# A change to a kernel

A Trainium2 kernel in raw Bass. Each change is traced through the code before it is run; then its result is given, and at the end why.

## The inputs

From the reference program:

~~~python
D_MODEL = 1024
BATCH = 1
SEQ = 256
DEPTH = 2
N_MIXERS = 4
PLE_DIM = 256
EPS = 1e-6
DSA_PATTERNS = ((128, 1), (512, 4), (2048, 16))
DSA_GROUPS = len(DSA_PATTERNS)
DSA_HEADS = 8
DSA_HEAD_DIM = D_MODEL // DSA_HEADS
DSA_IN = DSA_GROUPS * 3 * DSA_HEADS * DSA_HEAD_DIM
MLA_HEADS = D_MODEL // 64
MLA_Q_LORA = D_MODEL // 4
MLA_KV_LORA = D_MODEL // 8
MLA_NOPE = 64
MLA_ROPE = 32
MLA_V = 64
MLA_IN = MLA_Q_LORA + MLA_KV_LORA + MLA_ROPE
MLA_THETA = 10000.0
Q_BLOCK = 128
RET_HEADS = D_MODEL // 256
RET_QK = 256
RET_V = 512
RET_IN = RET_HEADS * (2 * RET_QK + 2 * RET_V)
RET_CHUNK = 128
RET_THETA = 10000.0
SSD_D_INNER = 2 * D_MODEL
SSD_HEAD_DIM = 64
SSD_HEADS = SSD_D_INNER // SSD_HEAD_DIM
SSD_GROUPS = 4
SSD_HEADS_PER_GROUP = SSD_HEADS // SSD_GROUPS
SSD_STATE = 128
SSD_CONV = 4
SSD_CONV_DIM = SSD_D_INNER + 2 * SSD_GROUPS * SSD_STATE
SSD_IN = SSD_D_INNER + SSD_CONV_DIM + SSD_HEADS
SSD_CHUNK = 128
MOE_GROUPS = 4
MOE_EXPERTS_PER_GROUP = 8
~~~

The reference program's inputs, by name, type and shape:

~~~text
x: float32 [1, 256, 1024]
p: float32 [2, 1, 256, 256]
norm_mix: float32 [2, 1024]
norm_moe: float32 [2, 1024]
norm_ple: float32 [2, 1024]
norm_final: float32 [1024]
dsa_w_in: float32 [1024, 9216]
dsa_w_out: float32 [1024, 1024]
mla_w_in: float32 [1024, 416]
mla_q_norm: float32 [256]
mla_w_qb: float32 [256, 1536]
mla_kv_norm: float32 [128]
mla_w_kvb: float32 [128, 2048]
mla_w_out: float32 [1024, 1024]
ret_w_in: float32 [1024, 6144]
ret_gn_w: float32 [2048]
ret_w_out: float32 [2048, 1024]
ssd_w_in: float32 [1024, 5152]
ssd_conv_w: float32 [4, 3072]
ssd_conv_b: float32 [3072]
ssd_dt_bias: float32 [32]
ssd_A_log: float32 [32]
ssd_D: float32 [32]
ssd_norm_w: float32 [2048]
ssd_w_out: float32 [2048, 1024]
moe_w_group: float32 [2, 1024, 4]
moe_b_group: float32 [2, 4]
moe_w_expert: float32 [2, 1024, 32]
moe_b_expert: float32 [2, 32]
moe_w_gate: float32 [2, 32, 1024, 512]
moe_w_up: float32 [2, 32, 1024, 512]
moe_w_down: float32 [2, 32, 512, 1024]
ple_w: float32 [2, 256, 1024]
ple_w_gate: float32 [2, 1024, 1024]
~~~

## The kernel

This version passes the check below. Parts that the changes do not touch are left out, as marked.

~~~python
from contextlib import ExitStack
import numpy as np
import concourse.bass as bass
from concourse import mybir
F32 = mybir.dt.float32
F32R = mybir.dt.float32r
I32 = mybir.dt.int32
U32 = mybir.dt.uint32
ALU = mybir.AluOpType
ACT = mybir.ActivationFunctionType
AX = mybir.AxisListType
P = 128
T = 256
TC = T // P
D = 1024
KD = D // P
EPS = 1e-6
BIG = 1.0e30
GROUPS, HEADS, DH = 3, 8, 128
# ... lines 20 to 27 left out
NG, EPG, NE, FF = 4, 8, 32, 512
NR = NG + NE
CW = 32
CAP = 32
GE = P // CW
NGRP = NE // GE
NSLOT = (NGRP + 1) * P
BODY = 8
ITERS = NE // BODY
PLE = 256
RING = 8
# ... lines 39 to 44 stand in the diff
V_TILE = KD * GROUPS * DH
HEAD_AREA = GROUPS * QK_TILE + V_TILE
HI_V = 0
HI_QK = HI_V + V_TILE
# ... lines 49 to 52 left out
class Tiles:
    DSA_OUT = 0
    MOE = [DSA_OUT + 2, 0]
    PLE = [MOE[0] + 3 * NE, 0]
    MLA = PLE[0] + 2
    MLA_OUT = MLA + 3
    MOE[1] = MLA_OUT + 2
    PLE[1] = MOE[1] + 3 * NE
    N = PLE[1] + 2
# ... lines 62 to 77 left out
    def used(t):
# ... lines 79 to 82 left out
        if Tiles.MLA_OUT <= t < Tiles.MOE[1]:
            return "mix_out", 3 * TC + 1 + t - Tiles.MLA_OUT
        l = 1 if t >= Tiles.MOE[1] else 0
# ... lines 86 to 92 stand in the diff
C_EID = C_SLOT + NGRP
C_GID = C_EID + NE
C_COS = C_GID + NE
C_SIN = C_COS + TC * HALF
C_END = C_SIN + TC * HALF
SCALED = {0: 0, 1: 1, 3: 2, 4: 3, 6: 4}
# ... lines 99 to 129 left out
class Link:
    def __init__(self, eng, sem):
        self.eng, self.sem, self.n, self.base = eng, sem, 0, 0
    def __call__(self, ins):
        self.n += 1
        ins.then_inc(self.sem, 1)
        self.eng.wait_ge(self.sem, self.base + self.n)
    def enter(self, it, per):
        self.base, self.before, self.per = it * per, self.n, per
# ... lines 139 to 141 left out
def build(nc, x, out, consts, distances, gains, routers, rows, p_t, dsa_w_in, dsa_w_out, mla_w_in, mla_w_qb,
          mla_w_kvb, mla_w_out, moe_w_gate, moe_w_up, moe_w_down, ple_w, ple_w_gate):
    ctx = ExitStack()
    with ctx:
# ... lines 146 to 148 left out
        def S(name):
            if name not in sems:
                sems[name] = ctx.enter_context(nc.semaphore(name))
            return sems[name]
        def sb_at(name, shape):
            at = -(-nc.sbuf_base // 32) * 32
# ... lines 155 to 158 left out
        x_sb = sb("x_sb", [P, TC, D])
# ... lines 160 to 163 left out
        small = sb("small", [P, 256])
# ... lines 165 to 168 left out
        ps = ctx.enter_context(nc.psum_tensor("ps", [P, 8, 512], F32))
# ... lines 170 to 182 left out
        def tile(t, k, n, at=0):
# ... lines 184 to 194 left out
        a_dist = scratch(8960, GROUPS, 2 * P)
# ... lines 196 to 211 left out
        hT_hi = one_pass("hT_hi", hs_at, 0, TC, KD, P)
        hT_lo = one_pass("hT_lo", hT_at, 0, KD, T)
# ... lines 214 to 230 left out
        e_wide_d = scratch(0, FF // P, D)
        e_y = scratch(4352, D)
# ... lines 233 to 245 left out
        e_pT = scratch(8712, PLE // P, T)
        p_w = scratch(9224, TC, D)
        g_hi = [one_pass(f"g_hi_{n}", scr_at, 4096 * n, KD, 512) for n in range(2)]
        g_lo = [[one_pass(f"g_lo_{l}_{n}", ring_at, SLOT * Tiles.slot(Tiles.PLE[l] + n), KD, 512) for n in range(2)]
# ... lines 250 to 252 left out
        p_sig = scratch(0, TC, D)
        r_w = scratch(12544, KD, NR)
        r_b = scratch(12544 + KD * NR, 2 * NR)
        junk_d, junk_a = [scratch(1024 * c, 512) for c in range(TC)], [scratch(1024 * c + 512, 512) for c in range(TC)]
# ... lines 257 to 262 stand in the diff
        m_ss = part(small, 12, TC, 2)
        m_rs = part(small, 16, TC, 2)
        m_mx = part(small, 20, 2, 2)
        m_nmx = [part(small, 200 + 4 * j, 2, 2) for j in range(3)]
        m_den = [part(small, 212 + 4 * j, 2, 2) for j in range(3)]
        gp8 = part(small, 40, TC, 8)
        gm8 = part(small, 56, TC, 8)
        ev8 = part(small, 72, TC, 8)
        ngm = small[:, 88:90]
        gsum = small[:, 90:92]
        eg4 = small[:, 92:96]
        gif = small[:, 96:98]
        ef = part(small, 98, TC, 2)
        dif = small[:, 102:104]
        rr = part(small, 104, TC, 2)
        fits = part(small, 108, TC, 2)
        wgt = part(small, 112, TC, 2)
        wov = part(small, 116, TC, 2)
        slot_of = part(small, 120, TC, 2)
        cmax = small[:, 124:125]
        w_in = part(small, 128, TC, 2)
        den1 = small[:, 132:134]
        ones = small[:, 136:137]
# ... lines 286 to 288 left out
        def bank(b, *dims):
            v = ps[:, b, :]
            return v if not dims else part(v, 0, *dims)
        junk_pd, junk_pa = [bank(4 + 2 * c) for c in range(TC)], [bank(5 + 2 * c) for c in range(TC)]
# ... lines 293 to 300 left out
        def _(sp):
            def wait_free(t, more=0):
                if Tiles.free(t) is not None:
                    sem, value = Tiles.free(t)
                    sp.wait_ge(S(sem), value + more)
            def load(t, src, k, n):
                wait_free(t)
                sp.dma_start(tile(t, k, n), src).then_inc(landed[Tiles.slot(t)], 16)
            def load_head(par, h, before=None):
                for g in range(GROUPS):
                    if before is not None:
                        sp.wait_ge(S("qk_ready"), GROUPS * before + g + 1)
# ... lines 313 to 317 left out
                if before is not None:
                    sp.wait_ge(S("v_ready"), TC * before + TC)
# ... lines 320 to 323 left out
            for c in range(TC):
                sp.dma_start(x_sb[:, c, :], x[0, c * P:(c + 1) * P, :]).then_inc(S(f"x_in_{c}"), 16)
                if c == 0:
                    sp.dma_start(cst[:, C_ID:C_LOW], consts[:, C_ID:C_LOW]).then_inc(S("ident_in"), 16)
# ... lines 328 to 345 left out
            def load_experts(l):
                for n in range(RING):
                    load_expert_tile(l, n)
                sp.wait_ge(S("scattered"), (NGRP + 1) * l + 1)
                sp.dma_start(x_sb[:, :, :], ple_w[l].rearrange("(k p) n -> p k n", p=P)).then_inc(S("p_in"), 16)
                with sp.Fori(0, ITERS - 1) as it:
# ... lines 352 to 355 left out
            def load_ple(l):
                for n in range(2):
                    load(Tiles.PLE[l] + n, ple_gate_v[l][n], KD, 512)
            def load_overflow(l):
                sp.wait_ge(S("flag_ready"), l + 1)
                count = sp.value_load(flag[0:1, l:l + 1], min_val=0, max_val=T)
                with sp.If(count > CAP):
                    sp.wait_ge(S("scattered"), (NGRP + 1) * (l + 1))
                    sp.sem_inc(S(f"o_down{l}"), 1)
                    with sp.Fori(0, NE) as e:
                        for j in range(3):
                            if j == 0:
                                sp.wait_ge(S(f"o_down{l}"), e + 1)
                            else:
                                sp.wait_ge(S(f"o_gate{l}" if j == 1 else f"o_up{l}"), TC * e + TC)
                            wide = (moe_w_gate, moe_w_up)[j % 2][l, bass.ds(e, 1), :, :]
                            sp.dma_start(e_wide_d if j == 2 else e_wide, expert_weights(l, e, j) if j == 2 else
# ... lines 373 to 380 left out
            for n in range(2):
                load(Tiles.MLA_OUT + n, mla_out_v[n], KD, 512)
            load_experts(1)
# ... lines 384 to 392 stand in the diff
            pool.memset(gp8, -BIG).then_inc(S("fills"), 1)
# ... lines 394 to 400 stand in the diff
                    pool.wait_ge(S("logits_ready"), TC)
                pool.dma_start(r_w, routers[l].rearrange("p (k n) -> p k n", k=KD)).then_inc(S("router_in"), 16)
                pool.wait_ge(S("router_in"), 16 * (l + 1))
# ... lines 404 to 410 left out
                if l == 1:
                    pool.dma_start(f_gain, rows[0:1, 2 * NR:2 * NR + D].partition_broadcast(P)
                                   ).then_inc(S("f_gain_in"), 16)
        def proj_bank(par, n):
            return ((GROUPS + TC) * par + n) % 2
        def wait_x(eng, i, c, n):
            if i == 0:
                eng.wait_ge(S(f"x_in_{c}"), 16)
            else:
                at = 2 * c + n if i in (1, 4) else 2 * n + c
                eng.wait_ge(S("x_added"), 4 * {1: 0, 3: 1, 4: 2, 6: 3}[i] + at + 1)
        @block.scalar
        def _(act):
            def table(func):
                at = next(spare)
                act.activation(small[0:1, at:at + 1], ones[0:1, :], func)
            def square(i, c):
                wait_x(act, i, c, 1)
                act.activation((junk_a if i in (0, 1, 4) else junk_pa)[c], x_sb[:, c, 512:D], ACT.Square, accum_out=ss[:, c, 1:2]).then_inc(S("sq_a"), 1)
            def scale(i, c):
                act.activation(hs[:, c, 4:8, :], x_sb[:, c, :].rearrange("p (t k) -> p k t", k=KD)[:, 4:8, :],
                               ACT.Copy, scale=rstd[:, c:c + 1]).then_inc(S("hs_a"), 1)
            def norm_chunk(i, c):
                square(i, c)
                act.wait_ge(S("var_ready"), TC * i + c + 1)
                act.activation(root[:, c:c + 1], root[:, c:c + 1], ACT.Sqrt, scale=1.0 / D).then_inc(S("root_ready"), 1)
                if i < 6:
                    act.wait_ge(S("rstd_ready"), TC * i + c + 1)
                    scale(i, c)
            def norm_aside(l, c):
                i = 3 * l + 1
                square(i, c)
                act.wait_ge(S("var_ready"), TC * i + c + 1)
                act.activation(root[:, c:c + 1], root[:, c:c + 1], ACT.Sqrt, scale=1.0 / D).then_inc(S("root_ready"), 1)
                act.wait_ge(S("hT_turned"), 4 * i + 2 * c + 2)
                act.copy(hT[:, 4:8, c * P:(c + 1) * P], bank(5 + 2 * c, 4, P)).then_inc(S("xT_copied_a"), 1)
                act.wait_ge(S("rstd_ready"), TC * i + c + 1)
# ... lines 448 to 465 left out
            def attend(h):
# ... lines 467 to 469 left out
                act.activation(s0, s0, ACT.Exp, bias=a_nmx[:, 0:1], scale=DSA_SCALE,
                               accum_out=a_den[:, 0:1]).then_inc(S("e_ready"), 1)
                act.activation(s1, s1, ACT.Exp, bias=a_nmx[:, 1:2], scale=DSA_SCALE,
                               accum_out=a_den[:, 1:2]).then_inc(S("e_ready"), 1)
# ... lines 474 to 506 left out
            for c in range(TC):
                act.wait_ge(S("hT_ready"), 2 * c + 2)
                act.copy(hT_hi[:, c, :, :], hT[:, :, c * P:(c + 1) * P]).then_inc(S("hT_high"), 1)
# ... lines 510 to 532 left out
            def experts(l):
                for c in range(TC):
                    act.wait_ge(S("ngm_ready"), 2 * l + c + 1)
                    act.activation(eg4, r_lg[:, c, 0:NG], ACT.Exp, bias=ngm[:, c:c + 1],
                                   accum_out=gsum[:, c:c + 1]).then_inc(S("gsum_ready"), 1)
# ... lines 538 to 541 left out
                with act.Fori(0, ITERS) as it:
                    for i in range(BODY):
# ... lines 544 to 550 left out
                        for q in (2, 3):
                            ins = act.copy(e_y[CW * (i % GE):CW * (i % GE) + CW, T * q:T * q + T],
                                           bank(6)[CW * q:CW * q + CW, 0:T])
                        ins.then_inc(S("y_copied_a"), 1)
                        if i == GE:
                            act.wait_ge(S("pw_ready"), ITERS * l + it + 1)
                            act.copy(p_w[:, :, bass.ds(T * it, T)], bank(7, TC, T)).then_inc(S("pw_copied"), 1)
                act.wait_ge(S("flag_ready"), l + 1)
                count = act.value_load(flag[0:1, l:l + 1], min_val=0, max_val=T)
                with act.If(count > CAP):
                    with act.Fori(0, NE) as e:
                        for c in range(TC):
                            act.wait_ge(S(f"o_gate{l}"), TC * e + c + 1)
# ... lines 564 to 569 stand in the diff
                def high_gate(n, ks):
                    t = Tiles.PLE[l] + n
                    wait_tile(act, t)
                    for k in ks:
                        act.activation(g_hi[n][:, k, :], tile(t, KD, 512)[:, k, :], ACT.Copy,
                                       scale=gain[:, k:k + 1]).then_inc(S("g_high"), 1)
                def take_x(c):
# ... lines 577 to 583 stand in the diff
                high_gate(0, range(EARLY))
                take_x(0)
                high_gate(0, range(EARLY, KD))
                take_x(1)
                for c in range(TC):
                    for b in range(2):
                        act.wait_ge(S("hT_turned"), 4 * i + 2 * c + b + 1)
                        act.copy(hT_hi[:, c, 4 * b:4 * b + 4, :], bank(4 + 2 * c + b, 4, P)).then_inc(S("hT_high"), 1)
                high_gate(1, range(KD))
                table(ACT.Sqrt)
                act.wait_ge(S("var_ready"), TC * i + TC)
                act.activation(root, root, ACT.Sqrt, scale=1.0 / D).then_inc(S("root_ready"), TC)
                table(ACT.Sigmoid)
                act.wait_ge(S("rstd_ready"), TC * i + TC)
# ... lines 598 to 607 stand in the diff
            experts(0)
            ple(0)
            for c in range(TC):
                act.wait_ge(S("lat_ready"), c + 1)
                for j, (a, b) in enumerate(((0, QL), (QL, QL + KVL))):
                    ins = act.activation(p_w[:, c, a:b], bank(c)[:, a:b], ACT.Square, accum_out=m_ss[:, c, j:j + 1])
                ins.then_inc(S("lat_sq"), 1)
                act.wait_ge(S("lat_var"), c + 1)
                act.activation(m_rs[:, c, :], m_ss[:, c, :], ACT.Sqrt).then_inc(S("lat_root"), 1)
# ... lines 617 to 624 left out
            def m_exps(j):
                act.wait_ge(S("m_nmx"), j + 1)
                for h2 in range(2):
                    for c, (a, b) in enumerate(((0, P), (P, 3 * P))):
                        ins = act.activation(m_s[j % 3][:, h2, a:b], m_s[j % 3][:, h2, a:b], ACT.Exp,
                                             bias=m_nmx[j % 3][:, c, h2:h2 + 1], scale=MLA_SCALE,
                                             accum_out=m_den[j % 3][:, c, h2:h2 + 1])
                ins.then_inc(S("m_exp"), 1)
# ... lines 633 to 655 left out
        def _(dve):
            link = Link(dve, S("dve_link"))
            def square(i, c):
                wait_x(dve, i, c, 0)
                dve.tensor_tensor_reduce(out=(junk_d if i in (0, 1, 4) else junk_pd)[c], in0=x_sb[:, c, 0:512], in1=x_sb[:, c, 0:512], scale=1.0,
                                         scalar=0.0, op0=ALU.mult, op1=ALU.add,
                                         accum_out=ss[:, c, 0:1]).then_inc(S("sq_d"), 1)
            def roots(i, a, b):
                dve.wait_ge(S("sq_d"), TC * i + b)
                dve.wait_ge(S("sq_a"), TC * SCALED[i] + b)
                dve.scalar_tensor_tensor(out=root[:, a:b], in0=ss[:, a:b, 0], scalar=EPS * D, in1=ss[:, a:b, 1],
                                         op0=ALU.add, op1=ALU.add).then_inc(S("var_ready"), b - a)
                unroot(i, a, b)
            def unroot(i, a, b):
                dve.wait_ge(S("root_ready"), TC * i + b)
                dve.reciprocal(rstd[:, a:b], root[:, a:b]).then_inc(S("rstd_ready"), b - a)
                dve.wait_ge(S("rstd_ready"), TC * i + b)
            def scale(i, c):
                dve.tensor_scalar(hs[:, c, 0:4, :], x_sb[:, c, :].rearrange("p (t k) -> p k t", k=KD)[:, 0:4, :],
                                  rstd[:, c:c + 1], None, ALU.mult).then_inc(S("hs_d"), 1)
# ... lines 676 to 687 left out
            def low_qk(h, g, par):
                dve.wait_ge(S("w_qk_high"), GROUPS * h + g + 1)
                dve.tensor_tensor(w_qk_lo[par][g], w_qk[par][g],
                                  w_qk_hi[(GROUPS * par + g) % 2].bitcast(F32), ALU.subtract).then_inc(S("w_qk_low"), 1)
            def low_v(h, par):
                dve.wait_ge(S("w_v_high"), h + 1)
                dve.tensor_tensor(w_v_lo[par], w_v[par], w_v_hi.bitcast(F32),
                                  ALU.subtract).then_inc(S("w_v_low"), 1)
# ... lines 696 to 702 left out
            def softmax_head(h):
                dve.wait_ge(S("s_ready"), h + 1)
                for g in range(GROUPS):
# ... lines 706 to 709 left out
                    ins = dve.scalar_tensor_tensor(out=a_s1[:, g, :], in0=a_dist[:, g, :], scalar=slope,
                                                   in1=src, op0=ALU.mult, op1=ALU.add)
                ins.then_inc(S("s_taken"), 1)
# ... lines 713 to 726 left out
            def step(h_att, h_proj, buf, first=False, last=False):
# ... lines 728 to 732 left out
                if not last:
                    low_qk(h_proj + 1, 0, 1 - buf)
                    low_qk(h_proj + 1, 1, 1 - buf)
                else:
                    for n in range(2):
                        dve.wait_ge(S("w_out_high"), n + 1)
                        dve.tensor_tensor(w_out_lo[n], tile(Tiles.DSA_OUT + n, KD, 512), w_out_hi[n].bitcast(F32),
                                          ALU.subtract).then_inc(S("w_out_low"), 1)
                    dve.wait_ge(S("o_high"), 1)
                    dve.tensor_tensor(a_o_lo[:, 0:HEADS - 1, :], a_o[:, 0:HEADS - 1, :],
                                      a_o_hi[:, 0:HEADS - 1, :].bitcast(F32), ALU.subtract).then_inc(S("o_low"), 1)
                copy_v(h_proj, buf, first)
            for c in range(TC):
                square(0, c)
                roots(0, c, c + 1)
                scale(0, c)
            for c in range(TC):
                gains_on(0, c)
            for c in range(TC):
                dve.wait_ge(S("hT_high"), c + 1)
                dve.tensor_tensor(hT_lo[:, :, c * P:(c + 1) * P], hT[:, :, c * P:(c + 1) * P],
                                  hT_hi[:, c, :, :].bitcast(F32), ALU.subtract).then_inc(S("hT_low"), 1)
            for g in range(GROUPS):
                low_qk(0, g, 0)
            low_v(0, 0)
# ... lines 758 to 765 stand in the diff
                step(2 * it + 1, 2 * it + 2, 0)
                step(2 * it + 2, 2 * it + 3, 1)
            link.leave(HEADS // 2 - 2)
            step(HEADS - 3, HEADS - 2, 0)
            step(HEADS - 2, HEADS - 1, 1, last=True)
# ... lines 771 to 774 left out
            dve.tensor_tensor(a_o_lo[:, HEADS - 1, :], bank(7)[:, 0:T], a_o_hi[:, HEADS - 1, :].bitcast(F32),
                              ALU.subtract).then_inc(S("o_low"), 1)
            def add_mixed(l):
                def add(c, n):
                    dve.wait_ge(S("mix_out"), 4 * l + 2 * c + n + 1)
                    x_half = x_sb[:, c, 512 * n:512 * n + 512]
                    dve.tensor_tensor(x_half, x_half, bank(2 * c + n), ALU.add).then_inc(S("x_added"), 1)
                return add
            def variance(i, c):
                square(i, c)
                dve.wait_ge(S("sq_d"), TC * i + c + 1)
                dve.wait_ge(S("sq_a"), TC * SCALED[i] + c + 1)
                dve.scalar_tensor_tensor(out=root[:, c:c + 1], in0=ss[:, c:c + 1, 0], scalar=EPS * D,
                                         in1=ss[:, c:c + 1, 1], op0=ALU.add, op1=ALU.add).then_inc(S("var_ready"), 1)
            def choose(l, c):
# ... lines 790 to 794 left out
                root_of = rstd[:, c:c + 1]
                dve.scalar_tensor_tensor(out=r_lg[:, c, :], in0=lg, scalar=root_of, in1=bias, op0=ALU.mult, op1=ALU.add)
                link(dve.scalar_tensor_tensor(out=gp8[:, c, 0:NG], in0=lg[:, 0:NG], scalar=root_of, in1=bias[:, 0:NG],
                                              op0=ALU.mult, op1=ALU.add))
                link(dve.max(gm8[:, c, :], gp8[:, c, :]))
# ... lines 800 to 804 left out
                link(dve.scalar_tensor_tensor(out=r_em[:, c, :], in0=r_em[:, c, :], scalar=-BIG,
                                              in1=r_lg[:, c, NG:NR], op0=ALU.add, op1=ALU.add))
                link(dve.max(ev8[:, c, :], r_em[:, c, :]))
                link(dve.max_index(ei8[:, c, :], ev8[:, c, :], r_em[:, c, :]))
                link(dve.tensor_copy(ef[:, c, :], ei8[:, c, 0:2]))
                for a, m in enumerate((r_m0, r_m1)):
                    ins = dve.tensor_scalar(m[:, c, :], cst[:, C_EID:C_EID + NE], ef[:, c, a:a + 1], None, ALU.is_equal)
                link(ins)
                dve.tensor_tensor(r_m[:, c, :], r_m0[:, c, :], r_m1[:, c, :], ALU.add).then_inc(S("choice_ready"), 1)
            def one_hot(c, grp):
                slots = e_iota[:, bass.ds(P * grp, P)]
                link(dve.tensor_scalar(e_oneh[:, c, :], slots, slot_of[:, c, 0:1], None, ALU.is_equal))
                return dve.scalar_tensor_tensor(out=e_oneh[:, c, :], in0=slots, scalar=slot_of[:, c, 1:2],
                                                in1=e_oneh[:, c, :], op0=ALU.is_equal, op1=ALU.add)
            def place(l, c):
                dve.wait_ge(S("choice_ready"), TC * l + c + 1)
                dve.wait_ge(S("ranks_ready"), TC * l + c + 1)
                for a, m in enumerate((r_m0, r_m1)):
                    ins = dve.tensor_tensor_reduce(out=r_junk[:, NE * a:NE * a + NE], in0=bank(5)[:, NE * c:NE * c + NE],
                                                   in1=m[:, c, :], scale=1.0, scalar=0.0, op0=ALU.mult,
                                                   op1=ALU.add, accum_out=rr[:, c, a:a + 1])
                link(ins)
                dve.tensor_scalar(fits[:, c, :], rr[:, c, :], float(CAP), None, ALU.is_lt)
                link(dve.scalar_tensor_tensor(out=slot_of[:, c, :], in0=ef[:, c, :], scalar=float(CW), in1=rr[:, c, :],
                                              op0=ALU.mult, op1=ALU.add))
                link(dve.scalar_tensor_tensor(out=slot_of[:, c, :], in0=slot_of[:, c, :], scalar=1.0,
                                              in1=fits[:, c, :], op0=ALU.add, op1=ALU.mult))
# ... lines 832 to 834 left out
            def weigh_choices(l):
                dve.wait_ge(S("dexp_ready"), l + 1)
                dve.wait_ge(S("gsum_ready"), 2 * l + 2)
                link(dve.scalar_tensor_tensor(out=den1, in0=dif, scalar=1.0, in1=gsum, op0=ALU.add, op1=ALU.mult))
# ... lines 839 to 846 stand in the diff
                dve.tensor_copy(flag[0:1, l:l + 1], cmax[0:1, :]).then_inc(S("flag_ready"), 1)
                for c in range(TC):
                    link(dve.tensor_scalar(r_wo[:, c, :], r_m0[:, c, :], wov[:, c, 0:1], None, ALU.mult))
                    link(dve.scalar_tensor_tensor(out=r_wo[:, c, :], in0=r_m1[:, c, :], scalar=wov[:, c, 1:2],
                                                  in1=r_wo[:, c, :], op0=ALU.mult, op1=ALU.add))
# ... lines 852 to 859 stand in the diff
                gain = part(wts, W_GAIN + (3 * l + 1) * KD, KD)
                dve.wait_ge(S("gathered"), (2 * (NGRP + 1)) * l + 2 * grp + half + 1)
                dve.tensor_tensor(e_xT[buf][:, 4 * half:4 * half + 4, :], src,
                                  gain[:, 4 * half:4 * half + 4].unsqueeze(2).to_broadcast([P, 4, P]),
                                  ALU.mult).then_inc(S("xT_ready"), 1)
            def experts(l):
                i, add = 3 * l + 1, add_mixed(l)
                add(0, 0)
                add(0, 1)
                variance(i, 0)
                unroot(i, 0, 1)
                scale(i, 0)
                take_turned(l, 0)
                add(1, 0)
                choose(l, 0)
                add(1, 1)
                variance(i, 1)
                take_turned(l, 1)
                unroot(i, 1, 2)
                scale(i, 1)
                place(l, 0)
                choose(l, 1)
                dve.tensor_tensor(dif, ev8[:, :, 1], ev8[:, :, 0], ALU.subtract).then_inc(S("dif_ready"), 1)
# ... lines 883 to 887 left out
                with dve.Fori(0, ITERS) as it:
                    link.enter(it, BODY + (1 + TC) * BODY // GE)
                    for i in range(BODY):
# ... lines 891 to 904 left out
                        for q in (0, 1):
                            ins = dve.tensor_copy(e_y[CW * (i % GE):CW * (i % GE) + CW, T * q:T * q + T],
                                                  bank(6)[CW * q:CW * q + CW, 0:T])
                        ins.then_inc(S("y_copied_d"), 1)
# ... lines 909 to 913 left out
                        if i % GE == 2:
                            for c in range(TC):
                                for a in range(2):
                                    ins = dve.tensor_scalar(e_wt[a][:, c, :], e_iota[:, bass.ds(P * grp, P)],
                                                            slot_of[:, c, a:a + 1], wgt[:, c, a:a + 1],
                                                            ALU.is_equal, ALU.mult)
                            link(ins)
                            dve.tensor_tensor(e_wt[0], e_wt[0], e_wt[1], ALU.add).then_inc(S("wt_ready"), 1)
                link.leave(ITERS)
                count = dve.value_load(flag[0:1, l:l + 1], min_val=0, max_val=T)
                with dve.If(count > CAP):
# ... lines 925 to 931 left out
                                                     op0=ALU.mult, op1=ALU.mult).then_inc(S(f"o_h{l}"), 1)
                            dve.wait_ge(S(f"o_turned{l}"), TC * e + c + 1)
                            dve.tensor_copy(o_hT, bank(4, 4, P)).then_inc(S(f"o_hT{l}"), 1)
# ... lines 935 to 941 stand in the diff
                    link(dve.tensor_tensor(g, g, p_w[:, c, 512 * n:512 * n + 512], ALU.mult))
                    x_half = x_sb[:, c, 512 * n:512 * n + 512]
                    dve.tensor_tensor(x_half, x_half, g, ALU.add).then_inc(S("x_added"), 1)
                return add
            def ple(l, finish):
                i = 3 * l + 2
                gain = part(wts, W_GAIN + i * KD, KD)
                def low_gate(n, ks):
                    for k in ks:
                        dve.wait_ge(S("g_high"), 2 * KD * l + KD * n + k + 1)
                        dve.scalar_tensor_tensor(out=g_lo[l][n][:, k, :], in0=tile(Tiles.PLE[l] + n, KD, 512)[:, k, :],
                                                 scalar=gain[:, k:k + 1], in1=g_hi[n][:, k, :].bitcast(F32),
                                                 op0=ALU.mult, op1=ALU.subtract).then_inc(S("g_low"), 1)
                def take_x(c):
                    dve.wait_ge(S("scattered" if c else "scattered_0"), (NGRP + c) * (l + 1))
                    dve.tensor_copy(x_sb[:, c, 0:512], bank(2 * c)).then_inc(S("y_taken_d"), 1)
# ... lines 958 to 960 left out
                for c in range(TC):
                    for b in range(2):
                        dve.wait_ge(S("hT_high"), TC + 2 * TC * l + 2 * c + b + 1)
                        dve.tensor_tensor(hT_lo[:, 4 * b:4 * b + 4, c * P:(c + 1) * P], bank(4 + 2 * c + b, 4, P),
                                          hT_hi[:, c, 4 * b:4 * b + 4, :].bitcast(F32),
                                          ALU.subtract).then_inc(S("hT_low"), 1)
                low_gate(0, range(EARLY - 1, KD))
                for c in range(TC):
                    dve.wait_ge(S("y_taken_a"), TC * l + c + 1)
                    dve.wait_ge(S("hT_low"), TC + 2 * TC * l + 2 * c + 2)
                    dve.tensor_tensor_reduce(out=ps[:, 4 + 2 * c:6 + 2 * c, :].rearrange("p a b -> p (a b)"),
                                             in0=x_sb[:, c, :], in1=x_sb[:, c, :], scale=1.0, scalar=0.0, op0=ALU.mult,
                                             op1=ALU.add, accum_out=ss[:, c, 0:1]).then_inc(S("sq_d"), 1)
                dve.wait_ge(S("sq_d"), TC * i + TC)
                dve.tensor_scalar(root, ss[:, :, 0], EPS * D, None, ALU.add).then_inc(S("var_ready"), TC)
                unroot(i, 0, TC)
                low_gate(1, range(KD))
                add, i = add_ple(l), 3 * l + 3
# ... lines 979 to 988 stand in the diff
            experts(0)
            ple(0, finish_first)
            cos = part(cst, C_COS, TC, HALF)
            sin = part(cst, C_SIN, TC, HALF)
            qg, kvg = part(wts, W_QG, QL // P), wts[:, W_KVG:W_KVG + 1]
            def lat_norm(c):
                dve.wait_ge(S("lat_sq"), c + 1)
                link(dve.tensor_scalar(m_ss[:, c, 0:1], m_ss[:, c, 0:1], 1.0 / QL, EPS, ALU.mult, ALU.add))
                dve.tensor_scalar(m_ss[:, c, 1:2], m_ss[:, c, 1:2], 1.0 / KVL, EPS, ALU.mult,
                                  ALU.add).then_inc(S("lat_var"), 1)
                dve.wait_ge(S("lat_root"), c + 1)
                link(dve.reciprocal(m_rs[:, c, :], m_rs[:, c, :]))
# ... lines 1001 to 1010 left out
                link(dve.tensor_tensor(t[3], k2, cc, ALU.mult))
                dve.tensor_tensor(kr[:, NOPE:NOPE + HALF], t[0], t[1], ALU.subtract)
                dve.tensor_tensor(kr[:, NOPE + HALF:QK], t[2], t[3], ALU.add).then_inc(S("kr_ready"), 1)
            def lat_gains(c):
                dve.wait_ge(S("lnT"), c + 1)
                cols = slice(c * P, (c + 1) * P)
                dve.tensor_tensor(m_qlT[:, :, cols], bank(2, 2, T)[:, :, cols],
                                  qg.unsqueeze(2).to_broadcast([P, 2, P]), ALU.mult).then_inc(S("lnT_copied"), 1)
                dve.tensor_scalar(m_kvT[:, cols], bank(3)[:, cols], kvg, None, ALU.mult).then_inc(S("lnT_copied"), 1)
# ... lines 1020 to 1025 left out
            for c in range(TC):
# ... lines 1027 to 1042 left out
                dve.tensor_tensor(q2, t[2], t[3], ALU.add).then_inc(S("q_rot"), 1)
# ... lines 1044 to 1049 left out
            def m_scores(j):
                dve.wait_ge(S("m_s_ready"), j + 1)
                src = ps[:, 0:2, 0:384] if j % 2 == 0 else ps[:, 5:7, 0:384]
                link(dve.tensor_tensor(m_s[j % 3], src, causal, ALU.add))
                dve.tensor_reduce(m_mx[:, 0, :], m_s[j % 3][:, :, 0:P], AX.X, ALU.max)
                link(dve.tensor_reduce(m_mx[:, 1, :], m_s[j % 3][:, :, P:3 * P], AX.X, ALU.max))
                dve.tensor_scalar(m_nmx[j % 3], m_mx, -MLA_SCALE, None, ALU.mult).then_inc(S("m_nmx"), 1)
            def m_probs(j):
                dve.wait_ge(S("m_exp"), j + 1)
                link(dve.reciprocal(m_den[j % 3], m_den[j % 3]))
                for h2 in range(2):
                    for c, (a, b) in enumerate(((0, P), (P, 3 * P))):
                        ins = dve.tensor_scalar(m_s[j % 3][:, h2, a:b], m_s[j % 3][:, h2, a:b],
                                                m_den[j % 3][:, c, h2:h2 + 1], None, ALU.mult)
                ins.then_inc(S("m_p"), 1)
# ... lines 1065 to 1072 left out
            for j in range(MH // 2):
                if j + 2 < MH // 2:
                    m_scores(j + 2)
                if j + 1 < MH // 2:
                    m_probs(j + 1)
                dve.wait_ge(S("m_pT_ready"), j + 1)
# ... lines 1079 to 1088 stand in the diff
            def turn_rows(i, c):
                if i == 0 and c == 0:
                    pe.wait_ge(S("ident_in"), 16)
                for b in range(2):
                    pe.wait_ge(S("hs_a" if b else "hs_d"), TC * SCALED[i] + c + 1)
                    for k in range(4):
                        mm = pe.transpose(bank(4 + 2 * c + b)[:, k * P:(k + 1) * P], hs[:, c, 4 * b + k, :], ident)
                    mm.then_inc(S("hT_turned"), 1)
            def turn_x(i, c):
                for b in range(2):
                    for k in range(4):
                        mm = pe.transpose(bank(4 + 2 * c + b)[:, k * P:(k + 1) * P],
                                          x_sb[:, c, (4 * b + k) * P:(4 * b + k + 1) * P], ident)
                    mm.then_inc(S("hT_turned"), 1)
            def three_pass(dst, w_hi, w_lo, x_hi, x_lo, first, last):
                pe.matmul(dst, w_hi, x_hi, start=first, stop=False)
                pe.matmul(dst, w_hi, x_lo, start=False, stop=False)
                return pe.matmul(dst, w_lo, x_hi, start=False, stop=last)
            def project_qk(h, g, buf, first=False):
# ... lines 1108 to 1113 left out
                for which in range(2):
                    cols = slice(which * DH, (which + 1) * DH)
                    for k in range(KD):
                        mm = three_pass(bank(proj_bank(buf, g))[:, which * T:which * T + T], hi[:, k, cols],
                                        lo[:, k, cols], hT_hi[:, :, k, :], hT_lo[:, k, :], k == 0, k == KD - 1)
# ... lines 1119 to 1176 left out
            for w, h in ((w_qk_hi[0], hT_hi), (w_qk_hi[0], hT_lo), (w_qk_lo[0][0], hT_hi)):
# ... lines 1178 to 1181 left out
                for which in range(2):
                    if w is w_qk_hi[0] and h is hT_hi and which == 1:
                        pe.wait_ge(S("w_qk_high"), 1)
                    for k in range(KD):
                        first = w is w_qk_hi[0] and h is hT_hi and which == 0 and k == 0
                        last = w is not w_qk_hi[0] and k == KD - 1
# ... lines 1188 to 1232 left out
            def experts(l):
# ... lines 1234 to 1253 left out
                def turn_added(c):
                    pe.wait_ge(S("x_added"), 8 * l + 2 * c + 2)
                    turn_x(i, c)
                def scaled(c):
                    pe.wait_ge(S("hs_d"), TC * SCALED[i] + c + 1)
                    pe.wait_ge(S("hs_a"), TC * SCALED[i] + c + 1)
# ... lines 1260 to 1287 left out
                with pe.Fori(0, ITERS) as it:
                    for i in range(BODY):
# ... lines 1290 to 1312 left out
                        for j in range(FF // P):
                            for q in range(4):
                                mm = pe.matmul(bank(6)[CW * q:CW * q + CW, 0:T], e_hT[:, CW * j:CW * j + CW],
                                               tile(t + 2, FF // P, D)[:, j, T * q:T * q + T],
# ... lines 1317 to 1320 left out
                        if i == GE:
                            pe.wait_ge(S("pT_in"), 16 * (l + 1))
                            pe.wait_ge(S("p_in"), 16 * (l + 1))
                            for c in range(TC):
                                for k in range(PLE // P):
                                    mm = pe.matmul(bank(7)[:, T * c:T * c + T], e_pT[:, k, c * P:(c + 1) * P],
                                                   x_sb[:, k, bass.ds(T * it, T)], start=(k == 0),
                                                   stop=(k == PLE // P - 1))
# ... lines 1329 to 1342 left out
                                                   e_y[:, 512 * n:512 * n + 512], start=False, stop=True,
                                                   skip_group_check=True)
                                mm.then_inc(S("scattered" if c == TC - 1 else "scattered_0"), 1)
# ... lines 1346 to 1352 stand in the diff
                            for c in range(TC):
                                for k in range(KD):
                                    mm = pe.matmul(bank(b + c), hT[:, k, c * P:(c + 1) * P], e_wide[:, k, :],
# ... lines 1356 to 1370 left out
            def ple(l):
# ... lines 1372 to 1374 left out
                    pe.wait_ge(S("y_taken_a"), TC * l + c + 1)
                    turn_x(i, c)
                high, low = TC + 2 * TC * l, TC + 2 * TC * l
# ... lines 1378 to 1386 stand in the diff
                            gate(c, n, k, hT_hi, g_hi[n], first=(k == 0))
# ... lines 1388 to 1395 stand in the diff
                                mm = gate(c, n, k, hT_hi, g_lo[l][n], last=(k == KD - 1))
                            mm.then_inc(S("pg_ready"), 1)
                    if n == 0:
                        for c in range(TC):
                            for k in range(KD):
                                if k % 4 == 0:
                                    pe.wait_ge(S("hT_low"), low + 2 * c + k // 4 + 1)
                                gate(c, n, k, hT_lo, g_hi[n])
                        for c in range(TC):
                            for k in range(KD):
                                if c == 0:
                                    pe.wait_ge(S("g_low"), 2 * KD * l + KD * n + k + 1)
                                mm = gate(c, n, k, hT_hi, g_lo[l][n], last=(k == KD - 1))
                            mm.then_inc(S("pg_ready"), 1)
            experts(0)
            ple(0)
            def turn_latents(c):
                cols = slice(c * P, (c + 1) * P)
                pe.wait_ge(S("ln_ready"), 2 * c + 2)
                for k in range(QL // P):
                    pe.transpose(bank(2, 2, T)[:, k, cols], m_lat[:, c, k * P:(k + 1) * P], ident)
                pe.transpose(bank(3)[:, cols], m_lat[:, c, QL:QL + KVL], ident)
# ... lines 1418 to 1553 left out
~~~

## The check

Each version is built for the chip and then run in the instruction-level simulator with its race detector on. The run must end, and the outputs must be finite and agree with the reference within bounds. A version can fail by a data race, a semaphore race, a deadlock, NaN or inf, wrong values, a read of memory that it has not written, or a refusal by the build. The simulator fills memory that was never written with NaN and refuses most reads of bytes that still belong to an earlier tile. The race detector takes semaphore waits and drains, with what follows from them, as order. Queue order serves between TensorE's matmuls and transposes, except in the row-tile case below; on another engine it does not order a compute instruction's write after an earlier compute instruction's read, whatever the distance. It also counts as data races, when nothing orders them, two engines on one PSUM bank and 32-partition quadrant, reads included; two matmuls from different row tiles of one tiling mode into one bank and quadrant; and two Pool instructions in which different Q7 cores both read or both write the same 16 partitions, the cores being counted from each operand's start partition. A wait on an engine's compute instruction covers its earlier compute instructions. Most reads of SBUF or PSUM bytes last written under another tensor's name are refused, padding included.

## Change 1, to the kernel above

~~~diff
--- before.py
+++ after.py
@@ -39,6 +39,8 @@
 SLOT = 4096
 BESIDE = 3
 EARLY = 5
+GATES = 5
+PART = 256
 DSLOTS = 6
 DTILES = GROUPS + 1
 QK_TILE = KD * 2 * DH
@@ -86,7 +88,7 @@
         if t < Tiles.PLE[l]:
             n = t - Tiles.MOE[l]
             return ("gate_ready", "up_ready", "down_ready")[n % 3], NE * l + n // 3 + 1
-        return "pg_ready", 2 * TC * l + TC * (t - Tiles.PLE[l] + 1)
+        return "pg_ready", GATES * l + (GATES if t > Tiles.PLE[l] else TC)
 C_ID, C_LOW, C_CAUSAL = 0, 128, 256
 C_SLOPE = C_CAUSAL + 384
 C_SLOT = C_SLOPE + GROUPS * HEADS
@@ -257,6 +259,7 @@
         f_gain = scratch(11272, D)
         ss = part(small, 0, TC, 2)
         rstd = small[:, 134:136]
+        ss_part = small[:, 137:138]
         root = small[:, 138:140]
         spare = iter(range(140, 200))
         a_mx, a_nmx, a_den = small[:, 4:6], small[:, 6:8], small[:, 8:10]
@@ -384,9 +387,11 @@
             load_overflow(1)
             load_ple(1)
             for c in range(TC):
-                sp.wait_ge(S("final_ready"), c + 1)
-                sp.dma_start(out[0, c * P:(c + 1) * P, :], x_sb[:, c, :]).then_inc(S("stored"), 16)
-            sp.wait_ge(S("stored"), 16 * TC)
+                for n in range(2):
+                    sp.wait_ge(S("final_a" if n else "final_d"), c + 1)
+                    sp.dma_start(out[0, c * P:(c + 1) * P, 512 * n:512 * n + 512], x_sb[:, c, 512 * n:512 * n + 512]
+                                 ).then_inc(S("stored"), 16)
+            sp.wait_ge(S("stored"), 32 * TC)
         @block.gpsimd
         def _(pool):
             pool.dma_start(wts[:, :], gains).then_inc(S("wts_in"), 16)
@@ -394,7 +399,7 @@
             pool.memset(ones, 1.0).then_inc(S("fills"), 1)
             pool.wait_ge(landed_dsa[GROUPS - 1], dsa_fills(0, 0, 2))
             pool.dma_start(cst[:, C_LOW:C_END], consts[:, C_LOW:C_END]).then_inc(S("cst_in"), 16)
-            pool.dma_start(a_dist, distances.rearrange("p (g n) -> p g n", g=GROUPS)).then_inc(S("dist_in"), 16)
+            pool.dma_start(a_dist, distances.rearrange("p (g n) -> p g n", g=GROUPS)).then_inc(S("cst_in"), 16)
             pool.dma_start(r_b, rows[0:1, 0:2 * NR].partition_broadcast(P)).then_inc(S("bias_in"), 16)
             for l in range(2):
                 if l == 1:
@@ -564,6 +569,11 @@
                             act.activation(o_sil[:, c, :], bank(4 + c), ACT.Silu,
                                            scale=rstd[:, c:c + 1]).then_inc(S(f"o_silu{l}"), 1)
                     act.wait_ge(S(f"o_down{l}"), NE + 1)
+            def final(c):
+                act.wait_ge(S("rstd_ready"), 6 * TC + c + 1)
+                act.wait_ge(S("x_gained"), c + 1)
+                act.activation(x_sb[:, c, 512:D], p_w[:, c, 512:D], ACT.Copy, scale=rstd[:, c:c + 1]
+                               ).then_inc(S("final_a"), 1)
             def ple(l):
                 i = 3 * l + 2
                 gain = part(wts, W_GAIN + i * KD, KD)
@@ -577,7 +587,7 @@
                     act.wait_ge(S("scattered" if c else "scattered_0"), (NGRP + c) * (l + 1))
                     act.copy(x_sb[:, c, 512:D], bank(2 * c + 1)).then_inc(S("y_taken_a"), 1)
                 def sigmoid(c, n):
-                    act.wait_ge(S("pg_ready"), 4 * l + 2 * n + c + 1)
+                    act.wait_ge(S("pg_ready"), GATES * l + 2 * n + c + 1)
                     act.activation(p_sig[:, c, 512 * n:512 * n + 512], bank(2 * c + n), ACT.Sigmoid,
                                    scale=rstd[:, c:c + 1]).then_inc(S("sig_ready"), 1)
                 act.wait_ge(S("scattered"), (NGRP + 1) * l + NGRP)
@@ -598,10 +608,27 @@
                 for c, n in ((0, 0), (1, 0), (0, 1)):
                     sigmoid(c, n)
                 table(ACT.Sqrt)
-                norm_chunk(3 * l + 3, 0)
-                sigmoid(1, 1)
+                i = 3 * l + 3
+                norm_chunk(i, 0)
+                if l == 1:
+                    final(0)
+                for h in range(2):
+                    cols = slice(512 + PART * h, 512 + PART * h + PART)
+                    act.wait_ge(S("pg_ready"), GATES * l + 4 + h)
+                    act.activation(p_sig[:, 1, cols], bank(3 - h)[:, 0:PART], ACT.Sigmoid,
+                                   scale=rstd[:, 1:2]).then_inc(S("sig_ready"), 1)
+                    if h == 0:
+                        act.wait_ge(S("x_part"), l + 1)
+                        act.activation(junk_pa[1][:, 0:PART], x_sb[:, 1, cols], ACT.Square,
+                                       accum_out=ss[:, 1, 1:2]).then_inc(S("sq_a"), 1)
                 table(ACT.Sqrt)
-                norm_chunk(3 * l + 3, 1)
+                act.wait_ge(S("var_ready"), TC * i + 2)
+                act.activation(root[:, 1:2], root[:, 1:2], ACT.Sqrt, scale=1.0 / D).then_inc(S("root_ready"), 1)
+                if l == 0:
+                    act.wait_ge(S("rstd_ready"), TC * i + 2)
+                    scale(i, 1)
+                else:
+                    final(1)
             table(ACT.Sqrt)
             for c in range(TC):
                 norm_aside(0, c)
@@ -758,8 +785,7 @@
             low_qk(1, 0, 1)
             low_qk(1, 1, 1)
             copy_v(0, 0, first=True)
-            dve.wait_ge(S("cst_in"), 16)
-            dve.wait_ge(S("dist_in"), 16)
+            dve.wait_ge(S("cst_in"), 32)
             step(0, 1, 1, first=True)
             with dve.Fori(0, HEADS // 2 - 2) as it:
                 link.enter(it, 4)
@@ -839,8 +865,7 @@
                 link(dve.reciprocal(w_in[:, :, 0], den1))
                 link(dve.tensor_tensor(w_in[:, :, 1], w_in[:, :, 0], dif, ALU.mult))
                 link(dve.tensor_tensor(wgt, w_in, fits, ALU.mult))
-                dve.tensor_tensor(wov, w_in, wgt, ALU.subtract).then_inc(S("slots_ready"), 1)
-                dve.wait_ge(S("slots_ready"), l + 1)
+                link(dve.tensor_tensor(wov, w_in, wgt, ALU.subtract))
             def spilled(l):
                 dve.wait_ge(S("counts_ready"), l + 1)
                 link(dve.tensor_reduce(cmax[0:1, :], bank(7)[0:1, 0:NE], AX.X, ALU.max))
@@ -852,8 +877,8 @@
             def overflow_rows(l):
                 for c in range(TC):
                     ins = dve.tensor_scalar(r_wo[:, c, :], r_wo[:, c, :], rstd[:, c:c + 1], None, ALU.mult)
-                ins.then_inc(S(f"o_w{l}"), 1)
-                dve.wait_ge(S(f"o_w{l}"), 1)
+                ins.then_inc(S(f"o_x{l}"), 1)
+                dve.wait_ge(S(f"o_x{l}"), 1)
                 gain = part(wts, W_ROUTER + KD * l, KD)
                 dve.tensor_tensor(hT[:, :, :], hT[:, :, :], gain.unsqueeze(2).to_broadcast([P, KD, T]), ALU.mult).then_inc(S(f"o_x{l}"), 1)
             def take_gathered(l, grp, half, buf, src=bank(7, 4, P)):
@@ -935,7 +960,7 @@
                     dve.wait_ge(S(f"o_down{l}"), NE + 1)
             def add_ple(l):
                 def add(c, n):
-                    dve.wait_ge(S("sig_ready"), 4 * l + 2 * n + c + 1)
+                    dve.wait_ge(S("sig_ready"), GATES * l + 2 * n + c + 1)
                     if c == 0 and n == 0:
                         dve.wait_ge(S("pw_copied"), ITERS * (l + 1))
                     g = p_sig[:, c, 512 * n:512 * n + 512]
@@ -979,10 +1004,41 @@
                 for c in range(TC):
                     add(c, 0)
                     square(i, c)
-                for c in range(TC):
-                    add(c, 1)
-                    roots(i, c, c + 1)
-                    finish(c)
+                add(0, 1)
+                if l == 1:
+                    final_gain(0, 0, D).then_inc(S("x_gained"), 1)
+                roots(i, 0, 1)
+                finish(0)
+                add_part(l, 0).then_inc(S("x_part"), 1)
+                dve.wait_ge(S("x_part"), l + 1)
+                if l == 1:
+                    final_gain(1, 0, 512 + PART)
+                dve.wait_ge(S("sq_d"), TC * i + 2)
+                dve.wait_ge(S("sq_a"), TC * SCALED[i] + 2)
+                link(dve.scalar_tensor_tensor(out=root[:, 1:2], in0=ss[:, 1:2, 0], scalar=EPS * D, in1=ss[:, 1:2, 1],
+                                              op0=ALU.add, op1=ALU.add))
+                add_part(l, 1).then_inc(S("x_added"), 1)
+                at = 4 * (3 if l else 1) + 4
+                dve.wait_ge(S("x_added"), at)
+                last = x_sb[:, 1, 512 + PART:D]
+                link(dve.tensor_tensor_reduce(out=junk_pd[1][:, 0:PART], in0=last, in1=last, scale=1.0, scalar=0.0,
+                                              op0=ALU.mult, op1=ALU.add, accum_out=ss_part))
+                dve.tensor_tensor(root[:, 1:2], root[:, 1:2], ss_part, ALU.add).then_inc(S("var_ready"), 1)
+                if l == 1:
+                    final_gain(1, 512 + PART, D).then_inc(S("x_gained"), 1)
+                unroot(i, 1, 2)
+                finish(1)
+            def add_part(l, h):
+                cols = slice(512 + PART * h, 512 + PART * h + PART)
+                dve.wait_ge(S("sig_ready"), GATES * l + 4 + h)
+                g, x_part = p_sig[:, 1, cols], x_sb[:, 1, cols]
+                link(dve.tensor_tensor(g, g, p_w[:, 1, cols], ALU.mult))
+                return dve.tensor_tensor(x_part, x_part, g, ALU.add)
+            def final_gain(c, a, b):
+                if c == 0:
+                    dve.wait_ge(S("f_gain_in"), 16)
+                    dve.wait_ge(S("x_added"), 4 * 3 + 3)
+                return dve.tensor_tensor(p_w[:, c, a:b], x_sb[:, c, a:b], f_gain[:, a:b], ALU.mult)
             def finish_first(c):
                 scale(3, c)
                 gains_on(3, c)
@@ -1079,10 +1135,9 @@
                 dve.tensor_copy(m_pT[j % 2][:, 0, :], bank(2)[:, 0:384]).then_inc(S("m_pT_copied_d"), 1)
             experts(1)
             def finish_last(c):
-                if c == 0:
-                    dve.wait_ge(S("f_gain_in"), 16)
-                dve.scalar_tensor_tensor(out=x_sb[:, c, :], in0=x_sb[:, c, :], scalar=rstd[:, c:c + 1], in1=f_gain,
-                                         op0=ALU.mult, op1=ALU.mult).then_inc(S("final_ready"), 1)
+                dve.wait_ge(S("x_gained"), c + 1)
+                dve.tensor_scalar(x_sb[:, c, 0:512], p_w[:, c, 0:512], rstd[:, c:c + 1], None,
+                                  ALU.mult).then_inc(S("final_d"), 1)
             ple(1, finish_last)
         @block.tensor
         def _(pe):
@@ -1346,7 +1401,7 @@
                 pe.wait_ge(S("flag_ready"), l + 1)
                 count = pe.value_load(flag[0:1, l:l + 1], min_val=0, max_val=T)
                 with pe.If(count > CAP):
-                    pe.wait_ge(S(f"o_x{l}"), 1)
+                    pe.wait_ge(S(f"o_x{l}"), 2)
                     with pe.Fori(0, NE) as e:
                         for j, b in ((0, 4), (1, 6)):
                             pe.wait_ge(S(f"o_landed{l}"), 16 * (3 * e + j + 1))
@@ -1378,9 +1433,25 @@
                 def gate(c, n, k, x_k, w, first=False, last=False):
                     return pe.matmul(bank(2 * c + n), x_k[:, c, k, :] if x_k is hT_hi else x_k[:, k, c * P:(c + 1) * P],
                                      w[:, k, :], start=first, stop=last)
+                def gate_part(h):
+                    if h == 1:
+                        pe.wait_ge(S("sig_ready"), GATES * l + 2)
+                    cols = slice(PART * h, PART * h + PART)
+                    for x_k, w in ((hT_hi, g_hi), (hT_lo, g_hi), (hT_hi, g_lo[l])):
+                        for k in range(KD):
+                            x_1 = x_k[:, 1, k, :] if x_k is hT_hi else x_k[:, k, P:2 * P]
+                            mm = pe.matmul(bank(3 - h)[:, 0:PART], x_1, w[1][:, k, cols], start=(x_k is hT_hi and w is g_hi and k == 0),
+                                           stop=(w is not g_hi and k == KD - 1))
+                    mm.then_inc(S("pg_ready"), 1)
                 for n in range(2):
                     pe.wait_ge(S("g_high"), 2 * KD * l + KD * n + KD)
                     for c in range(TC):
+                        if n == 1 and c == 1:
+                            gate_part(0)
+                            if l == 0:
+                                turn_rows(3, 0)
+                            gate_part(1)
+                            break
                         for k in range(KD):
                             if n == 0 and k % 4 == 0:
                                 pe.wait_ge(S("hT_high"), high + 2 * c + k // 4 + 1)
@@ -1388,8 +1459,6 @@
                         if n == 1:
                             for k in range(KD):
                                 gate(c, n, k, hT_lo, g_hi[n])
-                            if l == 0 and c == 1:
-                                turn_rows(3, 0)
                             for k in range(KD):
                                 if c == 0:
                                     pe.wait_ge(S("g_low"), 2 * KD * l + KD * n + k + 1)
~~~

### Trace

1. The hunks in diff order.
- Constants `GATES = 5` and `PART = 256`.
- `Tiles.used`: `pg_ready` thresholds for the two PLE tiles of each layer.
- `ss_part = small[:, 137:138]`.
- SP: four half-row stores on `final_d`/`final_a`, ending at `stored` 64.
- Pool: `a_dist` now increments `cst_in`; DVE waits for 32 and `dist_in` is gone.
- ACT: `final(c)`; `sigmoid` counts by 5; the last quarter (c=1, n=1) becomes two parts from banks 3 and 2, with a Square into bank 7 between them.
- DVE: `slots_ready` becomes a `link`; `o_w` is folded into `o_x`; the PLE tail is rewritten with `add_part`, `final_gain` and a new `finish_last`.
- PE: `o_x` waits for 2; `gate_part(h)` writes bank 3, then bank 2, with `turn_rows(3, 0)` between.

2. `pg_ready`. For n=0, c=0 and c=1 give 1 and 2. For n=1, c=0 gives 3, `gate_part(0)` 4 and `gate_part(1)` 5; `break` skips the old c=1 body. That makes five per layer. `sigmoid` waits for 2n+c+1: (0,0) 1, (1,0) 2, (0,1) 3; the parts wait for 4 and 5. For l=1 all are offset by 5. Tile PLE[l] is free at 5l+2, after the last `g_lo[l][0]` read; the next tile at 5l+5. The counts agree. A hard-coded `pg_ready` value in a left-out line would not be visible.

3. Bank 2 is reused by `gate_part(1)`. Has ACT read the (c=1, n=0) gate? PE waits `sig_ready >= 5l+2`, and ACT issues (0,0), (1,0), (0,1), so count 2 is exactly the read of bank 2. The result goes to columns 0:256 with `start` on the first of 24 matmuls and `stop` on the last; ACT reads `bank(3 - h)[:, 0:PART]` after count 5. Weight columns 256:512 match p_sig columns 768:1024. `g_low` for n=1 was waited for, all k, during c=0.

4. Does `turn_rows(3, 0)` before `gate_part(1)` spoil an operand? `hT_hi` shares `hs_at` with hs, and `hT_lo` shares `hT_at` with hT. `scale(3, 0)` writes hs chunk 0; `gains_on(3, 0)` works on chunk 0. `gate_part(1)` reads `x_k[:, 1, k, :]` and `x_k[:, k, P:2 * P]`, chunk 1 only. Those bytes were last written as `hT_hi`/`hT_lo`. In-place mixing by chunk already occurs at the start, where `hT_lo` chunk 0 is written before hT chunk 1 is read. Chunk 0's own readers ended at `pg_ready` 3, which precedes `sig_ready` 3, `add(0, 1)` and the scaling. `scale(3, 1)` follows `x_added` 8, hence `pg_ready` 5. No overlap.

5. Can layer 0 deadlock? PE stops in `turn_rows(3, 0)` for hs_d and hs_a at 2·2+1 = 5. DVE reaches `scale(3, 0)` after `add(0, 1)` (`sig_ready` 3), and `roots(3, 0, 1)` with ACT's square and root from `norm_chunk(3, 0)`. None of it needs `gate_part(1)`. ACT then waits for `pg_ready` 4, already given before `turn_rows`. DVE's `gains_on(3, 0)` gets its turned rows, then `add_part(0, 0)` waits for `sig_ready` 4. ACT's Square waits for `x_part` 1 from that add, before sigmoid h=1; DVE waits for `sq_a`, then for `sig_ready` 5. PE meanwhile has sent `pg_ready` 5. It advances.

6. PSUM junk. Square(3,0) uses bank 4 (DVE) and bank 5 (ACT); the transposes into them wait for hs_d and hs_a, later instructions of the same engines. Bank 7 under ACT's part Square was last written by DVE's `ps[:, 6:8, :]` reduce, and the `x_part` wait covers it. Bank 6 is written by `square(i, 1)` and again by the last reduce, with `dve.wait_ge(S("sq_d"), TC * i + 2)` between. No two engines are left unordered.

7. The c=1 variance. `ss[:, 1, 0]` covers 0:512, ACT's `ss[:, 1, 1]` 512:768, `ss_part` 768:1024. `sq_a` reaches 6 for i=3 and 10 for i=6, since `norm_chunk` gives one and the part Square one. The first root sum is linked, the last reduce is linked, then `root + ss_part` gives `var_ready` TC·i+2. EPS·D enters once. `rstd[:, 1:2]` is rewritten only after ACT's `root_ready`, which follows both part sigmoids.

8. `x_added` in a PLE: (0,0), (1,0), (0,1), last part: four. At l=1 that is 13, 14, 15, 16; `final_gain(0, ...)` waits for 15 and the last reduce for 16. At l=0 the end is 8, as `turn_added`'s 8·l+2c+2 needs. Columns 512:768 are covered by the self-wait on `x_part`.

9. `final_gain` overwrites `p_w`. Are earlier reads ordered, since DVE queue order does not order a write after a read? `add(c, n)` and `add_part` put the `p_w` product under `link`, whose wait closes each read before the overwrite. `final_gain(1, 0, 768)` leaves columns 768:1024 for `add_part(1, 1)`, and those are overwritten after its link. `f_gain` occupies 11272:12296, just above `p_w`, and `f_gain_in` is waited for at c=0.

10. Final writes into `x_sb`. ACT's half was read by ACT's Square (sq_a → DVE → var_ready or rstd_ready → ACT) and by DVE's `final_gain` (`x_gained`). For c=1 the DVE reduce of 768:1024 is linked before `var_ready`. DVE's half was read by `square` (`sq_d` waited) and `final_gain` (`finish_last` waits `x_gained`). `rstd` is waited for at 13 and 14. A per-partition scale on a Copy is what `scale` already uses. Each store waits for its half; four increments of 16 give 64.

11. Could layer 1 deadlock? ACT `final(0)` waits for `x_gained` 1, which DVE issues before `roots(6, 0, 1)`, so before any wait for ACT's root. `final(1)` waits for `x_gained` 2, issued before `unroot(6, 1, 2)`. No cycle.

12. The merged semaphores. `cst_in` has two 16-increments and the printed wait asks for 32, the full sum; the Trainium skill's DMA page makes only the full count mean that data landed. Another wait on `cst_in`, `dist_in` or `slots_ready` in a left-out line cannot be judged. `o_x`: DVE raises it to 1, waits, raises it to 2; PE waits for 2. The `wov` link uses the same counter as the links before it in `weigh_choices`.

13. `ss_part` column 137 lies between `ones` (136) and `root` (138); among printed views nothing else holds it. It is written by the reduce before its only read.

14. No printed line yields a fault. The riskiest new access is `gate_part(1)` into bank 2 beside ACT's sigmoid, closed by `pe.wait_ge(S("sig_ready"), GATES * l + 2)`; next is its `hT_lo` read beside `gains_on(3, 0)`, closed by disjoint chunks. The remaining doubt is over left-out waits on merged or recounted semaphores. The forecast is a pass.

Verdict before the run: it passes the check (chance of passing: 82 in 100).

### Result

The version passed the check.

## Why change 1 passed

A near version failed with a data race:

~~~text
PsumBankConflict: PSUM bank conflict (core 0): PE WRITE(ps) and the earlier Activation READ(ps) both use PSUM bank 3, partitions 0-31, and nothing orders them: the earlier instruction is Activation instruction #255 and engine PE is only synchronized with Activation instructions through #254.
Prior Instruction I-1192 : ACT Activation wait:S[pg_ready]>=4 out=[dt.float32@scr_set+1536:[[13056, 128], [1, 256]]] in=[dt.float32@ps_set+1536:[[4096, 128], [1, 256]], 0, dt.float32@small_set+135:[[256, 128], [1, 1]], 0] func=ActivationFunctionType.Sigmoid  update:S[sig_ready]++1
[cut]
~~~

From that version to this one:

~~~diff
--- before.py
+++ after.py
@@ -616,5 +616,5 @@
                     cols = slice(512 + PART * h, 512 + PART * h + PART)
                     act.wait_ge(S("pg_ready"), GATES * l + 4 + h)
-                    act.activation(p_sig[:, 1, cols], bank(3)[:, PART * h:PART * h + PART], ACT.Sigmoid,
+                    act.activation(p_sig[:, 1, cols], bank(3 - h)[:, 0:PART], ACT.Sigmoid,
                                    scale=rstd[:, 1:2]).then_inc(S("sig_ready"), 1)
                     if h == 0:
@@ -1435,9 +1435,11 @@
                                      w[:, k, :], start=first, stop=last)
                 def gate_part(h):
+                    if h == 1:
+                        pe.wait_ge(S("sig_ready"), GATES * l + 2)
                     cols = slice(PART * h, PART * h + PART)
                     for x_k, w in ((hT_hi, g_hi), (hT_lo, g_hi), (hT_hi, g_lo[l])):
                         for k in range(KD):
                             x_1 = x_k[:, 1, k, :] if x_k is hT_hi else x_k[:, k, P:2 * P]
-                            mm = pe.matmul(bank(3)[:, cols], x_1, w[1][:, k, cols], start=(x_k is hT_hi and w is g_hi and k == 0),
+                            mm = pe.matmul(bank(3 - h)[:, 0:PART], x_1, w[1][:, k, cols], start=(x_k is hT_hi and w is g_hi and k == 0),
                                            stop=(w is not g_hi and k == KD - 1))
                     mm.then_inc(S("pg_ready"), 1)
~~~

The easiest place to break is `gate_part(1)`, which PE may run while ACT is still reading the first part's gate out of bank 3. In the near version both parts lived in bank 3: ACT read columns 0:256 while PE wrote columns 256:512. The columns are disjoint, but the Trainium skill's PSUM page has two engines collide on a bank and 32-partition quadrant whatever the address, and the message names exactly that: PE's write against the Activation read of bank 3 that waits for `pg_ready` 4.

That value places it in layer 0. PE was ordered only through ACT #254, likely the `scale(3, 0)` whose `hs_a` increment `turn_rows(3, 0)` awaits; the reading sigmoid is the next, #255.

Here `bank(3 - h)[:, 0:PART]` sends the second part to bank 2. Its earlier reader is `sigmoid(1, 0)`, the second `sig_ready` increment of the layer, and `pe.wait_ge(S("sig_ready"), GATES * l + 2)` orders the write after it. ACT's two reads move with the writes, to bank 3 and then bank 2. Bank 3 is left alone by the second part, so the part-0 sigmoid may overlap it. Layer 1 has no `turn_rows` there and rests on the same wait.

On a chip. No chip run of this version is shown, and a pass in the simulator leaves that open.

The trace in hindsight. The forecast was right. Step 3 decided it: ACT issues (0,0), (1,0), (0,1), so `sig_ready` 5l+2 is the read of bank 2, and the part goes there with 24 matmuls. It did not say what bank 3 would have cost, but step 14 names the right access and line.

Recounted against the code: five `pg_ready` per layer, `hs_a` 5, `sq_a` 6 and 10, `x_added` 8 and 13 to 16, `rstd_ready` 13 and 14, `stored` 64. 

Step 12 rested on left-out waits for `cst_in`, `dist_in` and `slots_ready`, and step 2 on possible hard-coded `pg_ready` values. The pass settles these for the simulated run only.

To carry over. When one PSUM tile's work is split in parts so that an engine can read the first while PE computes the next, check that the parts lie in different banks or different 32-partition quadrants, since disjoint columns of one bank and quadrant still conflict. Then check that the bank taken for the later part has its own earlier read awaited.
